# A change to a kernel

A Trainium2 kernel in raw Bass. Each change is traced through the code before it is run; then its result is given, and at the end why.

## The inputs

From the reference program:

~~~python
D_MODEL = 2048
BATCH = 1
SEQ = 256
DEPTH = 2
CHUNK = 64
N_A_LAYERS = DEPTH // 2
N_B_LAYERS = DEPTH - N_A_LAYERS
MEM_LEN = 256
MEM_HEADS = 4
MEM_WIDTH = D_MODEL // 4
MEM_HEAD_DIM = MEM_WIDTH // MEM_HEADS
MAIN_WIDTH = D_MODEL - MEM_WIDTH
SSM_HEAD_DIM = 64
SSM_HEADS = MAIN_WIDTH // SSM_HEAD_DIM
SSM_GROUPS = 4
SSM_STATE = 128
CONV_WIDTH = 4
SSM_CONV_DIM = MAIN_WIDTH + 2 * SSM_GROUPS * SSM_STATE
IN_A_WIDTH = MAIN_WIDTH + SSM_CONV_DIM + SSM_HEADS + MEM_WIDTH
DT_MIN = 1e-3
DT_MAX = 1e-1
ATTN_HEAD_DIM = 64
ATTN_HEADS = MAIN_WIDTH // ATTN_HEAD_DIM
KV_HEADS = 4
WINDOW = 128
WINDOW_CHUNKS = WINDOW // CHUNK
ROPE_THETA = 10000.0
IN_B_WIDTH = MAIN_WIDTH + MEM_WIDTH
KV_WIDTH = 2 * KV_HEADS * ATTN_HEAD_DIM
PEER_HEADS = 8
PEER_KEYS = 128
PEER_EXPERTS = PEER_KEYS * PEER_KEYS
PEER_QUERY_DIM = 128
PEER_TOPK = 16
PEER_BLOCK = 128
DEEPNORM_ALPHA = (2.0 * DEPTH) ** 0.25
DEEPNORM_BETA = (8.0 * DEPTH) ** -0.25
LN_EPS = 1e-5
RMS_EPS = 1e-5
~~~

The reference program's inputs, by name, type and shape:

~~~text
x: float32 [1, 256, 2048]
mem: float32 [1, 256, 2048]
positions: int32 [1, 256]
w_in_a: float32 [1, 2048, 4632]
conv_w: float32 [1, 4, 2560]
conv_b: float32 [1, 2560]
dt_bias: float32 [1, 24]
a_log: float32 [1, 24]
d_skip: float32 [1, 24]
ssm_norm_g: float32 [1, 1536]
w_kv_shared: float32 [2048, 512]
w_in_b: float32 [1, 2048, 2048]
attn_sinks: float32 [1, 24]
w_mem_kv: float32 [2, 2048, 1024]
w_out: float32 [2, 2048, 2048]
ln_g: float32 [2, 2, 2048]
ln_b: float32 [2, 2, 2048]
peer_wq: float32 [2, 2048, 1024]
peer_subkeys: float32 [2, 8, 2, 128, 64]
peer_u: float32 [2, 16384, 2048]
peer_v: float32 [2, 16384, 2048]
~~~

## The kernel

This version passes the check below. Parts that the changes do not touch are left out, as marked.

~~~python
import itertools
import concourse.bass as bass
from concourse import mybir
F32 = mybir.dt.float32
F32R = mybir.dt.float32r
U32 = mybir.dt.uint32
I32 = mybir.dt.int32
BF16 = mybir.dt.bfloat16
ALU = mybir.AluOpType
ACT = mybir.ActivationFunctionType
AX = mybir.AxisListType
P = 128
TOK = 256
NT = TOK // P
D = 2048
KC = D // P
PC = D // 2
RING = 4
QX = 4
CQ = KC // QX
# ... lines 21 to 31 left out
PEER_H = 8
KEYS = 128
TOPK = 16
UNITS = NT * PEER_H
# ... lines 36 to 41 left out
S_MEM, S_INA, S_OUT, S_WQ, S_EXP, S_INB = 16, 36, KC, PEER_H, KEYS, 20
# ... lines 43 to 57 left out
T_U0 = T_WQ0 + S_WQ
T_INB = T_U0 + S_EXP
T_WQ1 = T_INB + S_INB
T_U1 = T_WQ1 + S_WQ
# ... lines 62 to 73 left out
NS = 64
ND = TOK - NS
PAIRS = PEER_H * TOPK // 2
SLOTS = 3
BODY = 4
TRIPS_E = S_EXP // BODY
HEAD_TRIPS = 16
REP_TRIP = 7
WIDE = 8
SPREAD0, SPREAD_END = HEAD_TRIPS * BODY // WIDE, S_EXP // WIDE
QUADS = ND // 4
Q_TRIP = QUADS // (SPREAD_END - SPREAD0)
# ... lines 86 to 91 stand in the diff
assert sum(map(sum, UNIT_LOWS)) == 2 * (HEAD_TRIPS - 1) * BODY
assert sum(map(sum, UNIT_DOTS)) + len(DOT_PIECE) * (SPREAD_END - SPREAD0) == PAIRS
ACC_FROM, ACC_TO = 2, 119
class Chain:
    def __init__(self, eng, sem, settled=None):
        self.settled = settled
        self.eng, self.sem, self.n, self.loop = eng, sem, 0, None
# ... lines 99 to 124 left out
def build(nc, dram):
    ctxs = []
    def sem(name):
        c = nc.semaphore(name)
        ctxs.append(c)
        return c.__enter__()
# ... lines 131 to 142 left out
    xh, xl = xx[:, :, 0, :], xx[:, :, 1, :]
# ... lines 144 to 146 left out
    hring = sb("hring", [P, BODY, ND], F32)
    act_at = at[0]
    act_t = sb("act_t", [P, 2, ND], F32)
    act = sb("act", [P, 2, 2 * TOK], F32R)
    act_l, act_h = act[:, :, 0:TOK], act[:, :, TOK:2 * TOK]
    ffn_dup, ffn_l, ffn_h = act[:, :, 0:NS], act[:, :, NS:NS + ND], act[:, :, NS + ND:NS + 2 * ND]
# ... lines 153 to 160 left out
    hid = sb("hid", [P, PAIRS], F32)
    ident_r = sb("ident_r", [P, P], F32R)[:, :]
# ... lines 163 to 165 left out
    def A(off, *shape, dt=F32):
        n = 1
        for k in shape:
            n *= k
        assert off + n <= S_EXP * TOK
        v = arena[:, off:off + n]
        if dt is not F32:
            v = v.bitcast(dt)
        names = "abcd"[:len(shape)]
        if len(shape) == 1:
            return v
        return v.rearrange(f"p ({' '.join(names)}) -> p {' '.join(names)}",
                           **{c: k for c, k in zip(names[1:], shape[1:])})
    psc = nc.psum_tensor("ps", [P, 8, 512], F32)
    ctxs.append(psc)
    ps = psc.__enter__()
# ... lines 182 to 199 left out
    dtw_f = nc.alloc_sbuf_tensor_at("dtw_r", [P, (KC + 2) * 2 * SSM_HEADS], F32R, offset=arena_at + 4 * 31488)
# ... lines 201 to 208 left out
    vn1 = A(22672, NT, TOK)
# ... lines 210 to 213 left out
    ang = A(25872, 6, TOK)
    kvt_all = A(0, S_MEM, TOK)
    vn_spill = A(4096, 2, 512)
    xn = A(0, NT, D)
# ... lines 218 to 241 stand in the diff
    gate_s = sel_t[:, 0, 0:PAIRS]
    raw_full = [sem(f"raw_full{j}") for j in range(RING)]
    hi_ready, lo_ready, piece_used = sem("hi_ready"), sem("lo_ready"), sem("piece_used")
    evac_done, cross_out, fold_done = sem("evac_done"), sem("cross_out"), sem("fold_done")
# ... lines 246 to 252 left out
        sem(n) for n in ("dt_ready", "dtx_ready", "dte_ready", "dtl_in", "dtl_ready"))
# ... lines 254 to 265 left out
    acth_ready, actl_ready, act_ready = sem("acth_ready"), sem("actl_ready"), sem("act_ready")
    ident_ready = sem("ident_ready")
    var_ready, std_ready, rstd_ready = sem("var_ready"), sem("std_ready"), sem("rstd_ready")
    xn0_ready, xn1_ready = sem("xn0_ready"), sem("xn1_ready")
    xtr_ready, xta_ready = sem("xtr_ready"), sem("xta_ready")
    xtd_ready = sem("xtd_ready")
# ... lines 272 to 278 stand in the diff
    rot_ready, rope_done, kdup_ready, kdup_evac = (sem(n) for n in ("rot_ready", "rope_done", "kdup_ready", "kdup_evac"))
    vtr1_ready, vn1_ready = sem("vtr1_ready"), sem("vn1_ready")
    out_done = sem("out_done")
    xr_ready, xr_evac = sem("xr_ready"), sem("xr_evac")
# ... lines 283 to 285 left out
    gs_ready, hid_ready, hidg_ready = sem("gs_ready"), sem("hid_ready"), sem("hidg_ready")
    low_moved, up_moved = sem("low_moved"), sem("up_moved")
    dup_ready, xz_ready = sem("dup_ready"), sem("xz_ready")
# ... lines 289 to 291 left out
    h_dram, spill = dram["h"], dram["spill"]
# ... lines 293 to 297 left out
    def _(sp):
        def piece(src, row, p, j, first=False):
            if not first:
                sp.wait_ge(lo_ready, p - (RING - 1))
            sp.dma_start(raw[:, j, :], src[row, :, :]).then_inc(raw_full[j], 16)
# ... lines 303 to 312 left out
        for dst, name in ((ident_in, "ident"), (iota, "iota"), (par[:, 0:C_COLS], "cols")):
            sp.dma_start(dst, dram[name]).then_inc(consts_in, 16)
        sp.dma_start(par[:, C_COLS:R_EPS], dram["rows"].partition_broadcast(P)).then_inc(consts_in, 16)
        sp.dma_start(lcon[:, 0:2, :], dram["tri"]).then_inc(l0_in, 16)
        sp.dma_start(dtw[:, :, :], dram["dtw"]).then_inc(l0_in, 16)
        stream(w_in, RING, RING, 2 * S_MEM - RING)
        for q in range(QX):
            sp.wait_ge(x_ready, q + 1)
            load_x("xT", q)
        sp.wait_ge(vn_ready, 4)
        sp.dma_start(spill[:, 0:1024], kvt_all[:, 8:12, :]).then_inc(spill_done, 16)
        sp.dma_start(spill[:, 1024:2048], vn_spill[:, :, :]).then_inc(spill_done, 16)
        stream(w_in, P_INA, P_INA, 2 * (S_INA + S_OUT + S_WQ))
        def experts(layer, u0, v0):
            row0 = layer * 2 * S_EXP
            sp.wait_ge(x_ready, QX * (3 if layer == 0 else 5))
            sp.dma_start(subk[:, :, :], dram["subk"][layer, :, :, :]).then_inc(subk_in, 16)
            sp.dma_start(rep, dram["rep"]).then_inc(subk_in, 16)
            def v_piece(k, n, j):
                sp.wait_ge(lo_ready, k * 2 + (v0 + n - (RING - 1)))
                sp.dma_start(raw[:, j, :], v_in[k + (layer * S_EXP + n // 2), :, n % 2, :]).then_inc(raw_full[j], 16)
# ... lines 334 to 366 stand in the diff
        sp.wait_ge(x_ready, QX * 4)
        sp.dma_start(rcon[:, :, :], dram["rcon"]).then_inc(l1_in, 16)
        sp.dma_start(posi, dram["pos"].partition_broadcast(P)).then_inc(l1_in, 16)
        sp.wait_ge(spill_done, 32)
        sp.dma_start(kvt[:, 0:4, :], spill[:, 0:1024]).then_inc(l1_in, 16)
        sp.dma_start(vn[:, :, :], spill[:, 1024:2048]).then_inc(l1_in, 16)
        stream(w_in, P_INB - 4 * S_EXP + RING, P_INB + RING, 2 * (S_INB + S_OUT + S_WQ) - RING)
        experts(1, P_U1, P_V1)
        for q in range(QX):
            sp.wait_ge(xta_ready, 3 * 8 + 2 * (q + 1))
            sp.wait_ge(xtd_ready, 3 * 8 + 2 * (q + 1))
            sp.dma_start(dram["out"][:, q * CQ:(q + 1) * CQ, :], xt[:, q * CQ:(q + 1) * CQ, :]).then_inc(out_done, 16)
        sp.wait_ge(out_done, 16 * QX)
    @block.scalar
    def _(act):
        own = Chain(act, act_own)
        def hi(p, j, first=False):
# ... lines 384 to 388 left out
            nc.scalar.activation(wh[:, j, :], raw[:, j, :], ACT.Copy).then_inc(hi_ready, 1)
# ... lines 390 to 394 left out
        def t_stage(p0, t0, n, evac, lead_first=False, done=0):
            def close(k, bank, *pieces):
# ... lines 397 to 399 left out
                act.wait_ge(fold_done, k + (t0 + 1))
# ... lines 401 to 410 left out
        def take_side(p0, k, bank, n=TOK):
            act.wait_ge(piece_used, k * 2 + (p0 + 2))
            nc.scalar.activation(cross[:, 0:n], ps[:, bank, n:2 * n], ACT.Copy).then_inc(cross_out, 1)
        def copy_out(dst):
            def evac(k, bank):
                nc.scalar.activation(dst(k), ps[:, bank, 0:TOK], ACT.Copy).then_inc(evac_done, 1)
            return evac
        def n_stage(p0, n, source):
            with act.Fori(0, n // 2) as i:
                for s in range(2):
                    for e in range(2):
                        hi(i * RING + (p0 + 2 * s + e), 2 * s + e)
                    nc.scalar.activation(act_h[:, s, :], source(i, s), ACT.Copy).then_inc(acth_ready, 1)
        def split_input(n):
            for q in range(QX):
                act.wait_ge(memx_in[q], 16 * (n + 1))
                nc.scalar.activation(xh[:, q * CQ:(q + 1) * CQ, :], in_raw[:, q * CQ:(q + 1) * CQ, :],
                                     ACT.Copy).then_inc(xh_ready, 1)
        def attention(layer):
# ... lines 430 to 443 left out
            for i in range(len(groups) + 3):
                if i < len(groups):
                    exps(i, groups[i][0])
                if 0 <= i - 2 < len(groups):
# ... lines 448 to 451 left out
                    nc.scalar.activation(pt[:, g % 2, :, :, :], ps[:, 4:6, :].rearrange("p a (b c) -> p a b c", b=2),
                                         ACT.Copy).then_inc(pt_evac, 1)
                if 0 <= i - 3 < len(groups):
# ... lines 455 to 460 left out
                    else:
                        nc.scalar.activation(cat[:, MC + 2 * c:MC + 2 * c + 2, :],
                                             ps[:, 6 + g % 2, :].rearrange("p (a b) -> p a b", a=2),
                                             ACT.Copy, scale=1.0 / ALPHA).then_inc(o_evac, 1)
        def norm(n, p_end, p_next):
            if n < 3:
                ahead(p_next)
            if n % 2:
                for half in range(2):
                    act.wait_ge(piece_used, p_end - 1 + half)
                    nc.scalar.activation(y_tile[NS:P, half * PC:(half + 1) * PC],
                                         ps[0:NS, 2 * half:2 * half + 2, :].rearrange("p a b -> p (a b)"),
                                         ACT.Copy).then_inc(up_moved, 1)
# ... lines 474 to 482 left out
            for q in range(QX):
                b = 2 * q
                act.wait_ge(xtr_ready, 8 * n + b + 1)
                for c in (2 * b, 2 * b + 1):
                    gain, shift = C_LN + 2 * n * KC + c, C_LN + (2 * n + 1) * KC + c
# ... lines 488 to 490 left out
                if n < 3:
                    act.wait_ge(xta_ready, 8 * n + 2 * (q + 1))
                    act.wait_ge(xtd_ready, 8 * n + 2 * (q + 1))
                    nc.scalar.activation(xh[:, q * CQ:(q + 1) * CQ, :], xt[:, q * CQ:(q + 1) * CQ, :],
                                         ACT.Copy).then_inc(xh_ready, 1)
        def experts(layer, u0, v0, t0):
# ... lines 497 to 510 stand in the diff
                nc.scalar.activation(sel[:, 2, :], sel[:, 2, :], ACT.Exp).then_inc(ge_ready, 1)
            def trip(i, slabs, first=False, spread=False, spread_first=False, exp_at=None, final=False):
                for s in range(slabs):
                    if s == exp_at:
                        softmax_exp()
                    ahead = [] if final and s == slabs - 1 else [2 * s + 2, 2 * s + 3]
                    if first and s == 0:
                        ahead = [0, 1, 2, 3]
                    else:
                        take_side(u0, i * slabs + (s - 1), (s - 1) % 2, ND)
                    for n in ahead[:-1]:
                        hi(i * (2 * slabs) + (u0 + n), n % RING)
                    if not (first and s == 0):
                        gelu(i * slabs + (s - 1), s - 1)
                    for n in ahead[-1:]:
# ... lines 526 to 534 stand in the diff
                nc.scalar.activation(xrep[:, b * 512:(b + 1) * 512], ps[:, 2 + b, :], ACT.Copy).then_inc(xr_evac, 1)
            with act.Fori(1, HEAD_TRIPS - 1) as i:
                trip(i, BODY)
            trip(HEAD_TRIPS - 1, BODY, exp_at=2)
            for w in range(2):
                act.wait_ge(selt_ready, layer * 3 + w + 1)
                nc.scalar.activation(sel_t[:, w, :], ps[:, 2 + w, NS:TOK], ACT.Copy).then_inc(selt_evac, 1)
            for i in range(SPREAD0, SPREAD_END):
# ... lines 543 to 565 stand in the diff
        nc.scalar.activation(dtw_r[:, 0:KC, 0, :], dtw[:, :, :], ACT.Copy).then_inc(dtwh_ready, 1)
        nc.scalar.activation(dtw_r[:, KC:KC + 2, 0, :], dtw[:, 0:2, :], ACT.Copy).then_inc(dtwh_ready, 1)
        nc.scalar.activation(dtw_r[:, KC:KC + 2, 1, :], dtw[:, 0:2, :], ACT.Copy).then_inc(dtwh_ready, 1)
        for n in range(4):
            act.wait_ge(vtr_ready, n + 1)
            dst = vn[:, n, :] if n < 2 else vn_spill[:, n - 2, :]
            nc.scalar.activation(dst, ps[:, 2 + n, :], ACT.Copy).then_inc(vn_ready, 1)
        nc.scalar.activation(kvt[:, 0:4, :], kvt_all[:, 0:4, :], ACT.Copy).then_inc(vn_ready, 1)
# ... lines 574 to 587 left out
        nc.scalar.activation(adt_r[:, 0, :], dts[:, 6, :], ACT.Copy).then_inc(adth_ready, 1)
        for g in range(GROUPS):
            act.wait_ge(cb_ready, g + 1)
            nc.scalar.activation(cbm[:, g, P:2 * P], ps[:, 2 + g, P:2 * P], ACT.Copy).then_inc(cbo_ready, 1)
        act.wait_ge(evac_done, T_INA + S_INA)
# ... lines 593 to 628 left out
        for k in range(KV_HEADS):
            act.wait_ge(kdup_ready, k + 1)
            nc.scalar.activation(kdup[:, k, :], ps[:, 2 + k, 0:TOK], ACT.Copy).then_inc(kdup_evac, 1)
        act.wait_ge(vtr1_ready, 1)
        nc.scalar.activation(vn1[:, :, :], ps[:, 6, :].rearrange("p (a b) -> p a b", a=2), ACT.Copy).then_inc(vn1_ready, 1)
# ... lines 634 to 641 left out
    def _(pe):
        def mm(out, lhs, rhs, start, stop, **kw):
            return nc.tensor.matmul(out, lhs, rhs, start=start, stop=stop, **kw)
        def fold(slab, par_, t0=0):
# ... lines 646 to 648 left out
        def slab_t(piece, slab, par_, s4, first=False, x_from=None, then=None, lone=False, t0=0):
            if not first:
                pe.wait_ge(evac_done, slab - 1)
# ... lines 652 to 669 left out
        def t_stage(p0, t0, n, x_count):
# ... lines 671 to 676 left out
            with pe.Fori(1, n // 2) as i:
                for s in range(2):
                    slab_t(i * RING + (p0 + 2 * s), i * 2 + (t0 + s), s, s)
            fold(t0 + n - 1, 1)
        def slab_n(piece, chunk, s):
            pe.wait_ge(actl_ready, chunk + 1)
            for e in range(2):
                j = 2 * s + e
                pe.wait_ge(lo_ready, piece + (e + 1))
                for t in range(NT):
                    a_h, a_l = (a[:, s, t * P:(t + 1) * P] for a in (act_h, act_l))
                    for q in range(2):
                        out = ps[:, 4 * t + 2 * e + q, :]
                        w_hi, w_lo = (w[:, j, q * 512:(q + 1) * 512] for w in (wh, wl))
                        mm(out, a_h, w_hi, False, False, skip_group_check=True)
                        mm(out, a_h, w_lo, False, False, skip_group_check=True)
                    for q in range(2):
# ... lines 694 to 708 stand in the diff
        def slab_v(piece, chunk, dup, s):
            pe.wait_ge(actl_ready, chunk + 1)
            pe.wait_ge(dup_ready, dup)
            both, a_h, a_l = act[:, s, 0:2 * NS], ffn_h[:, s, NS:ND], ffn_l[:, s, NS:ND]
            for e in range(2):
                j = 2 * s + e
                pe.wait_ge(lo_ready, piece + (e + 1))
                for q in range(2):
                    w_hi, w_lo = (w[:, j, q * 512:(q + 1) * 512] for w in (wh, wl))
                    split, whole = ps[:, 2 * e + q, :], ps[:, 4 + 2 * e + q, :]
                    mm(split, both, w_hi, False, False, skip_group_check=True)
                    mm(split, both, w_lo, False, False, skip_group_check=True)
                    mm(whole, a_h, w_hi, False, False, skip_group_check=True)
                    mm(whole, a_h, w_lo, False, False, skip_group_check=True)
# ... lines 723 to 729 stand in the diff
        def to_dims(n):
            pe.wait_ge(xn0_ready, 2 * n + 1)
            pe.wait_ge(xn1_ready, 2 * n + 1)
            for b in range(8):
# ... lines 734 to 737 left out
                for c in range(2):
                    for t in range(NT):
# ... lines 740 to 792 left out
        def experts(layer, u0, v0, t0):
            pe.wait_ge(subk_in, 32 * (layer + 1))
            pe.wait_ge(evac_done, t0)
            for b in range(UNITS // 4):
                if b == 3:
                    pe.wait_ge(sc_evac, 4 * layer + 1)
                for u4 in range(4):
                    u = 4 * b + u4
                    t, h = u // PEER_H, u % PEER_H
                    for half in range(2):
                        rows = slice(64 * half, 64 * half + 64)
                        last = mm(ps[:, 2 + 2 * (b % 3) + half, u4 * P:(u4 + 1) * P],
                                  qt[rows, h, t * P:(t + 1) * P], subk[rows, h, :], True, True)
                last.then_inc(sc_ready, 1)
            def spread(q):
# ... lines 808 to 813 stand in the diff
                last.then_inc(g_ready, 1)
            def trip(i, slabs, first=False, spreads=False):
                for s in range(slabs):
                    then = None
                    if spreads:
                        def then(e, s=s):
                            if 2 * s + e in Q_PIECE:
                                spread((i - SPREAD0) * Q_TRIP + Q_PIECE.index(2 * s + e))
                    slab_t(i * (2 * slabs) + (u0 + 2 * s), i * slabs + (t0 + s), s % 2, s, then=then,
                           lone=first and s == 0, t0=NS)
            def replicate(values):
                mm(ps[:, 7, 0:P], rep, values, True, True).then_inc(rep_ready, 1)
            trip(0, BODY, first=True)
            pe.wait_ge(sc_evac, 4 * (layer + 1))
            for b in range(4):
                for c in range(4):
                    for r in range(2):
                        last = mm(ps[r * NS:(r + 1) * NS, 2 + b, c * P:(c + 1) * P], xt[:, 4 * b + c, 0:NS], ident,
                                  True, True)
                last.then_inc(xr_ready, 1)
            with pe.Fori(1, REP_TRIP) as i:
                trip(i, BODY)
            pe.wait_ge(sidx_ready, layer + 1)
            replicate(idx_f)
            with pe.Fori(REP_TRIP, HEAD_TRIPS) as i:
                trip(i, BODY)
            pe.wait_ge(sel_ready, layer + 1)
            pe.wait_ge(xr_evac, 4 * (layer + 1))
            for w in range(3):
                for t in range(NT):
                    last = nc.tensor.transpose(ps[:, (2, 3, 6)[w], t * P:(t + 1) * P], sel[:, w, t * P:(t + 1) * P],
                                               ident)
                last.then_inc(selt_ready, 1)
            pe.wait_ge(idx_ready, layer + 1)
# ... lines 848 to 858 stand in the diff
        pe.wait_ge(evac_done, T_MEM + S_MEM)
        for n in range(4):
            for h in range(MEM_HEADS):
                last = nc.tensor.transpose(ps[:, 2 + n, h * P:(h + 1) * P],
                                           kvt_all[:, 8 * (n // 2) + 4 + h, (n % 2) * P:(n % 2 + 1) * P], ident)
            last.then_inc(vtr_ready, 1)
        pe.wait_ge(dtw_ready, 1)
        for c in range(KC):
# ... lines 867 to 869 left out
            mm(ps[:, 6, 0:TOK], w, xh[:, c, :], c == 0, False)
            last = mm(ps[:, 6, 0:TOK], w, xl[:, c, :], False, c == KC - 1)
# ... lines 872 to 874 left out
        for t in range(NT):
# ... lines 876 to 881 left out
        mm(ps[:, 6, 64:88], strict, dts[:, 6, 0:24], True, True).then_inc(cs_ready, 1)
        pe.wait_ge(silu_done, 1)
        for g in range(GROUPS):
            b_t, c_t = xc[:, MC + g, :], xc[:, MC + GROUPS + g, :]
            mm(ps[:, 2 + g, 0:TOK], b_t[:, 0:P], c_t, True, True)
            mm(ps[:, 2 + g, TOK:TOK + P], b_t[:, P:TOK], c_t[:, P:TOK], True, True).then_inc(cb_ready, 1)
        pe.wait_ge(silu_done, 2)
        pe.wait_ge(evac_done, T_INA + S_INA)
# ... lines 890 to 900 left out
        def rows(h):
            if h >= 2:
                pe.wait_ge(ex_ready, h - 1)
            bank = ps[:, 6 + h % 2, :]
# ... lines 905 to 909 left out
            mm(bank[:, 2 * P:3 * P], ident_b, later_b, False, True, skip_group_check=True).then_inc(row_ready, 1)
# ... lines 911 to 941 left out
        pe.wait_ge(evac_done, T_INB + S_INB)
        for n in range(14):
# ... lines 944 to 946 left out
            mm(ps[:, n % 2, 0:TOK], rcon[:, 0, :], proj1[:, c, :], True, True).then_inc(rot_ready, 1)
        for k in range(KV_HEADS):
            pe.wait_ge(rope_done, 2)
            mm(ps[:, 2 + k, 0:TOK], rcon[:, 1 + k % 2, :], proj1[:, k // 2, :], True, True).then_inc(kdup_ready, 1)
# ... lines 951 to 966 left out
    def _(pool):
# ... lines 968 to 973 left out
        for layer in range(2):
            base = 2 * PAIRS * layer
            pool.wait_ge(evac_done, (T_U0, T_U1)[layer])
            nc.gpsimd.memset(xx[:, :, :, 0:NS].bitcast(F32), 0.0).then_inc(xz_ready, 1)
            pool.wait_ge(xz_ready, layer + 1)
# ... lines 979 to 981 left out
            for j in range(PAIRS):
                gather(v_rows, base + PAIRS + j, j)
                if j == SLOTS - 1:
                    pool.wait_ge(slot_free, base + PAIRS)
                    nc.gpsimd.memset(vacc[NS:P, :], 0.0).then_inc(vacc_ready, 1)
                    pool.wait_ge(vacc_ready, layer + 1)
    @block.vector
    def _(dve):
# ... lines 990 to 1007 left out
        def low_quarter(src, n, q):
            part = slice(q * CQ, (q + 1) * CQ)
# ... lines 1010 to 1012 left out
        def act_low(src, chunk, low_of, high_of):
            dve.wait_ge(acth_ready, chunk + 1)
            v.tensor_tensor(low_of, src, high_of.bitcast(F32), ALU.subtract).then_inc(actl_ready, 1)
# ... lines 1016 to 1021 left out
        def attention(layer):
            n0, groups = ATT0[layer], ATT[layer]
            def top(g):
                swa, c = groups[g]
                s, bank = (n0 + g) % 3, 2 * ((n0 + g) % 2)
# ... lines 1027 to 1045 left out
                v.tensor_scalar(negm, mx, -1.0, None, ALU.mult).then_inc(negm_ready, 1)
            def normalise(g):
# ... lines 1048 to 1055 left out
                v.tensor_tensor(ssb[:, s, :, :], ssb[:, s, :, :], den.unsqueeze(2).broadcast_to([P, 4, TOK]),
                                ALU.mult).then_inc(pn_ready, 1)
# ... lines 1058 to 1069 left out
        def norm(n, p_end, p_next):
# ... lines 1071 to 1092 left out
            v.tensor_scalar(lnmv[:, :, 5:6], lnmv[:, :, 0:1], -1.0, None, ALU.mult).then_inc(var_ready, 1)
# ... lines 1094 to 1099 left out
            v.tensor_tensor(lnmv[:, :, 4:5], lnmv[:, :, 5:6], lnmv[:, :, 3:4], ALU.mult).then_inc(rstd_ready, 1)
            for b in (0, 2):
                v.tensor_scalar(xn[:, 1, b * 512:(b + 2) * 512], ps[:, 4 + b:6 + b, :].rearrange("p a b -> p (a b)"),
                                lnmv[:, 1, 0:1], lnmv[:, 1, 3:4], ALU.subtract, ALU.mult).then_inc(xn1_ready, 1)
            for q in range(QX):
                b = 2 * q + 1
                dve.wait_ge(xtr_ready, 8 * n + b + 1)
                for c in (2 * b, 2 * b + 1):
                    gain, shift = C_LN + 2 * n * KC + c, C_LN + (2 * n + 1) * KC + c
                    v.tensor_scalar(xt[:, c, :], ps[:, b, (c % 2) * TOK:(c % 2 + 1) * TOK], par[:, gain:gain + 1],
                                    par[:, shift:shift + 1], ALU.mult, ALU.add).then_inc(xtd_ready, 1)
# ... lines 1111 to 1114 left out
        def experts(layer, u0, v0, c0):
            for b in range(UNITS // 4):
                dve.wait_ge(sc_ready, 4 * layer + b + 1)
                bank = 2 + 2 * (b % 3)
                v.tensor_copy(sc[:, 4 * b:4 * b + 4, :, :].rearrange("p u t k -> p t u k"),
                              ps[:, bank:bank + 2, :].rearrange("p t (u k) -> p t u k", u=4)).then_inc(sc_evac, 1)
# ... lines 1121 to 1132 left out
            def dot():
# ... lines 1134 to 1137 left out
                v.scalar_tensor_tensor(out=rows_u, in0=rows_u, scalar=1.0, in1=xrep, op0=ALU.mult, op1=ALU.mult,
                                       accum_out=hid[:, j:j + 1]).then_inc(slot_free, 1)
            def unit(i):
# ... lines 1141 to 1193 left out
                if head:
# ... lines 1195 to 1197 left out
                    if i == PEER_H:
                        v.scalar_tensor_tensor(out=idx_f, in0=sel[:, 0, 0:P], scalar=float(KEYS), in1=sel[:, 1, 0:P],
                                               op0=ALU.mult, op1=ALU.add).then_inc(sidx_ready, 1)
# ... lines 1201 to 1203 left out
            for i in range(UNITS + 1):
                if i == PEER_H + 2:
# ... lines 1206 to 1208 left out
                    own.mark(v.tensor_scalar(idx[0:NS, :], ps[0:NS, 7, 0:PAIRS], float(layer * KEYS * KEYS), None, ALU.add))
                    own.sync()
                    v.tensor_scalar(idx[NS:P, :], ps[NS:P, 7, PAIRS:2 * PAIRS], float(layer * KEYS * KEYS), None,
# ... lines 1212 to 1214 left out
            v.tensor_copy(gsm[:, 0, 0:1], iota[:, 0:1]).then_inc(gd_ready, 1)
            low(1)
            dve.wait_ge(ge_ready, layer + 1)
            gates = sel[:, 2, :].rearrange("p (u k) -> p u k", k=TOPK)
            own.mark(v.tensor_reduce(gsm[:, 0, :], gates, AX.X, ALU.add))
            low(1)
            own.sync()
            own.link(v.tensor_scalar(gsm[:, 0, :], gsm[:, 0, :], ALPHA, None, ALU.mult))
            own.mark(v.reciprocal(gsm[:, 1, :], gsm[:, 0, :]))
            low(1)
# ... lines 1225 to 1232 stand in the diff
                                         sel_t[:, :, quad].unsqueeze(3).broadcast_to([P, 2, 4, P]), ALU.is_equal))
# ... lines 1234 to 1239 stand in the diff
                    if i == 0 and n == 1:
                        dve.wait_ge(selt_evac, 2 * layer + 2)
                        dve.wait_ge(selt_ready, 3 * layer + 3)
                    if n + 1 in Q_PIECE:
                        spread(i * Q_TRIP + Q_PIECE.index(n + 1))
                    if n in DOT_PIECE:
                        dot()
            assert next(at_piece) == 2 * S_EXP and next(at_dot) == PAIRS
            dve.wait_ge(slot_free, PAIRS * (2 * layer + 1))
            v.tensor_copy(gsm_s, iota[:, 0:1]).then_inc(hid_ready, 1)
            dve.wait_ge(rep_ready, 2 * layer + 2)
            dve.wait_ge(hot_ready, (layer + 1) * QUADS)
# ... lines 1252 to 1269 stand in the diff
                    own.link(v.tensor_tensor(hid[:, :], hid[:, :], gate_s, ALU.mult))
                    dve.wait_ge(vacc_ready, layer + 1)
                due = min(PAIRS, max(0, k + 1 - ACC_FROM) * PAIRS // (ACC_TO - ACC_FROM + 1))
                for j in range(done, due):
# ... lines 1274 to 1276 left out
                    v.scalar_tensor_tensor(out=vacc, in0=rows_v, scalar=hid[:, j:j + 1], in1=vacc,
                                           op0=ALU.mult, op1=ALU.add).then_inc(slot_free, 1)
# ... lines 1279 to 1286 left out
        v.tensor_copy(ident_r, ident_in).then_inc(ident_ready, 1)
# ... lines 1288 to 1291 left out
        v.tensor_tensor(dtw_r[:, 0:KC, 1, :], dtw[:, :, :], dtw_r[:, 0:KC, 0, :].bitcast(F32), ALU.subtract).then_inc(dtw_ready, 1)
# ... lines 1293 to 1316 left out
        with dve.Fori(0, 4) as i:
            own.enter(i, 0, FIVE * CONV_W)
            dve.wait_ge(evac_done, i * FIVE + (T_INA + FIVE))
# ... lines 1320 to 1344 left out
        for g in range(GROUPS):
            dve.wait_ge(cbo_ready, g + 1)
            v.tensor_tensor(cbm[:, g, :].rearrange("p (a b) -> p a b", a=3)[:, 0:3:2, :],
                            ps[:, 2 + g, 0:384].rearrange("p (a b) -> p a b", a=3)[:, 0:3:2, :],
                            lcon[:, 0, :].unsqueeze(1).broadcast_to([P, 2, P]), ALU.mult).then_inc(cbm_ready, 1)
# ... lines 1350 to 1369 left out
        def gate_y(c):
# ... lines 1371 to 1374 left out
            v.tensor_tensor(cat[:, c, :], cat[:, c, :], proj[:, XBC_C + c, LPAD:LPAD + TOK],
                            ALU.mult).then_inc(y_done, 1)
        for h in range(SSM_HEADS):
# ... lines 1378 to 1382 left out
            v.tensor_tensor(mt[:, s, :], ex[:, s, :], cbm[:, h // 6, :], ALU.mult).then_inc(m_ready, 1)
# ... lines 1384 to 1424 left out
        dve.wait_ge(evac_done, T_INB + S_INB)
# ... lines 1426 to 1464 left out
def kernel(x, mem, positions, w_in_a, conv_w, conv_b, dt_bias, a_log, d_skip, ssm_norm_g, w_kv_shared, w_in_b,
# ... lines 1466 to 1511 left out
    for k, a in arrays.items():
        dram[k[3:]] = nc.dram_tensor(k, a.shape, mybir.dt.from_np(a.dtype), kind="ExternalInput").ap()
    dram["out"] = nc.dram_tensor("out_x", (P, KC, TOK), F32, kind="ExternalOutput").ap()
    dram["h"] = nc.dram_tensor("h_scratch", (S_EXP, P, ND), F32, kind="Internal").ap()
    dram["spill"] = nc.dram_tensor("kv_scratch", (P, 2048), F32, kind="Internal").ap()
# ... lines 1517 to 1520 left out
~~~

## The check

Each version is built for the chip and then run in the instruction-level simulator with its race detector on. The run must end, and the outputs must be finite and agree with the reference within bounds. A version can fail by a data race, a semaphore race, a deadlock, NaN or inf, wrong values, a read of memory that it has not written, or a refusal by the build. The simulator fills memory that was never written with NaN and refuses most reads of bytes that still belong to an earlier tile. The race detector takes semaphore waits and drains, with what follows from them, as order. Queue order serves between TensorE's matmuls and transposes, except in the row-tile case below; on another engine it does not order a compute instruction's write after an earlier compute instruction's read, whatever the distance. It also counts as data races, when nothing orders them, two engines on one PSUM bank and 32-partition quadrant, reads included; two matmuls from different row tiles of one tiling mode into one bank and quadrant; and two Pool instructions in which different Q7 cores both read or both write the same 16 partitions, the cores being counted from each operand's start partition. A wait on an engine's compute instruction covers its earlier compute instructions. Most reads of SBUF or PSUM bytes last written under another tensor's name are refused, padding included.

## Change 1, to the kernel above

~~~diff
--- before.py
+++ after.py
@@ -86,6 +86,7 @@
 Q_PIECE = (2, 4, 7, 10, 12, 15)
 DOT_PIECE = (2, 5, 8, 10, 13, 15)
 HOUT = 2
+KEPT = HEAD_TRIPS * BODY
 assert Q_TRIP == len(Q_PIECE) and QUADS * 4 == ND
 UNIT_LOWS = [(1, 1, 1, 1, 1, 1, 0)] * PEER_H + [(1, 1, 1, 1, 1, 2, 1), (1, 2, 1, 2, 1, 2, 1)] * (PEER_H // 2)
 UNIT_DOTS = [(0,) * 7] * (PEER_H + 2) + [(0, 0, 0, 0, 0, 0, 1)] + [(0, 0, 1, 0, 1, 0, 1)] * 5
@@ -218,24 +219,25 @@
     xt = A(4096, KC, TOK)
     lnst = A(20200, NT, 4, 6)
     lnmv = A(20300, NT, 8)
-    sc = A(0, UNITS, 2, KEYS)
     qt = A(8192, PEER_H, TOK)
     subk = A(10240, PEER_H, KEYS)
-    sw = A(11264, 2, 2, KEYS)
-    top_v = A(11776, 2, TOPK)
-    top_i = A(11808, 2, TOPK, dt=U32)
-    top_f = A(11840, 2, TOPK)
-    cand = A(11872, 2, TOPK, TOPK)
-    best_v = A(12384, TOPK)
-    best_i = A(12400, 3, TOPK, dt=U32)
-    best_f = A(12448, 2, TOPK)
-    pick = A(12480, 2 * TOPK, TOPK)
-    sel = A(12992, 3, UNITS * TOPK)
-    gsm = A(13760, 2, UNITS)
+    sc = A(12288, UNITS, 2, KEYS)
+    sw = A(16384, 2, 2, KEYS)
+    top_v = A(16896, 2, TOPK)
+    top_i = A(16928, 2, TOPK, dt=U32)
+    top_f = A(16960, 2, TOPK)
+    cand = A(16992, 2, TOPK, TOPK)
+    best_v = A(17504, TOPK)
+    best_i = A(17520, 3, TOPK, dt=U32)
+    best_f = A(17568, 2, TOPK)
+    pick = A(17600, 2 * TOPK, TOPK)
+    sel = A(18112, 3, UNITS * TOPK)
+    gsm = A(18880, 2, UNITS)
     gsm_s = par[:, R_EPS + 1:R_EPS + 2]
-    gate_of = A(0, KEYS, ND)
-    rep = A(13800, P)
-    idx_f = A(13952, P)
+    rep = A(18944, P)
+    idx_f = A(19072, P)
+    h_kept = A(0, KEPT, ND)
+    gate_of = A(KEPT * ND, S_EXP - KEPT, ND)
     gbuf = [A(S_EXP * ND + j * D, D) for j in range(SLOTS)]
     xrep = A(S_EXP * ND + SLOTS * D, D)
     vacc, y_tile, low_t = xrep, xrep, gbuf[0]
@@ -272,7 +274,7 @@
     sc_ready, sc_evac = sem("sc_ready"), sem("sc_evac")
     gd_ready, ge_ready, sel_ready, selt_ready, selt_evac = (
         sem(n) for n in ("gd_ready", "ge_ready", "sel_ready", "selt_ready", "selt_evac"))
-    hot_ready, g_ready, g_evac = sem("hot_ready"), sem("g_ready"), sem("g_evac")
+    hot_ready, g_ready, g_evac, g_mul = (sem(n) for n in ("hot_ready", "g_ready", "g_evac", "g_mul"))
     h_stored = [sem(f"h_stored{j}") for j in range(HOUT)]
     h_loaded = [sem(f"h_loaded{j}") for j in range(BODY)]
     trig_in, trig_ready, cossin_ready = sem("trig_in"), sem("trig_ready"), sem("cossin_ready")
@@ -334,33 +336,35 @@
             def store(k, j):
                 sp.wait_ge(evac_done, k + ((T_U0, T_U1)[layer] + 1))
                 sp.dma_start(h_dram[k, :, :], hring[:, j % HOUT, :]).then_inc(h_stored[j % HOUT], 16)
-            def u_trip(i, first):
+            def u_trip(i, stored=()):
                 for j in range(BODY):
                     for n in (2 * j, 2 * j + 1):
                         piece(u_in, i * (2 * BODY) + (row0 + n), i * (2 * BODY) + (u0 + n), n % RING)
-                    if not first or j == BODY - 1:
+                    if j in stored:
                         store(i * BODY + (j - 3), j + 1)
-            u_trip(0, True)
-            with sp.Fori(1, TRIPS_E) as i:
-                u_trip(i, False)
+            with sp.Fori(0, HEAD_TRIPS) as i:
+                u_trip(i)
+            u_trip(HEAD_TRIPS, stored=(3,))
+            with sp.Fori(HEAD_TRIPS + 1, TRIPS_E) as i:
+                u_trip(i, stored=range(BODY))
             for k in range(S_EXP - 3, S_EXP):
                 store(k, k)
-            for n in range(RING):
-                v_piece(0, n, n)
-            for j in range(HOUT):
-                sp.wait_ge(h_stored[j], 16 * (layer + 1) * (S_EXP // HOUT))
-            for j in range(BODY):
-                sp.dma_start(hring[:, j, :], h_dram[j, :, :]).then_inc(h_loaded[j], 16)
-            for n in range(RING, 2 * BODY):
-                v_piece(0, n, n % RING)
-            def v_trip(i):
+            def v_trip(i, loaded=False):
                 for j in range(BODY):
-                    sp.wait_ge(act_ready, i * BODY + (layer * S_EXP + j - BODY + 1))
-                    sp.dma_start(hring[:, j, :], h_dram[i * BODY + j, :, :]).then_inc(h_loaded[j], 16)
+                    if loaded:
+                        sp.wait_ge(act_ready, i * BODY + (layer * (S_EXP - KEPT) - KEPT + j - BODY + 1))
+                        sp.dma_start(hring[:, j, :], h_dram[i * BODY + j, :, :]).then_inc(h_loaded[j], 16)
                     for n in (2 * j, 2 * j + 1):
                         v_piece(i * BODY, n, n % RING)
-            with sp.Fori(1, S_EXP // BODY) as i:
+            v_trip(0)
+            for j in range(HOUT):
+                sp.wait_ge(h_stored[j], 16 * (layer + 1) * ((S_EXP - KEPT) // HOUT))
+            for j in range(BODY):
+                sp.dma_start(hring[:, j, :], h_dram[KEPT + j, :, :]).then_inc(h_loaded[j], 16)
+            with sp.Fori(1, HEAD_TRIPS + 1) as i:
                 v_trip(i)
+            with sp.Fori(HEAD_TRIPS + 1, TRIPS_E) as i:
+                v_trip(i, loaded=True)
         experts(0, P_U0, P_V0)
         for j in range(RING):
             piece(w_in, P_INB - 4 * S_EXP + j, P_INB + j, j)
@@ -497,14 +501,17 @@
             def gelu(k, j):
                 j %= 2
                 act.wait_ge(fold_done, k + (t0 + 1))
-                stores = (k - j) * (16 // HOUT) + layer * 16 * (S_EXP // HOUT)
-                if not (isinstance(k, int) and stores == 0):
-                    act.wait_ge(h_stored[j], stores)
-                nc.scalar.activation(hring[:, j, :], ps[:, j, 0:ND], ACT.Gelu).then_inc(evac_done, 1)
-            def gates_out(q, k):
+                kept = not isinstance(k, int) or k < KEPT
+                if not kept:
+                    stores = layer * ((S_EXP - KEPT) // HOUT) + (k - KEPT) // HOUT
+                    if stores:
+                        act.wait_ge(h_stored[j], 16 * stores)
+                nc.scalar.activation(h_kept[:, k, :] if kept else hring[:, j, :], ps[:, j, 0:ND],
+                                     ACT.Gelu).then_inc(evac_done, 1)
+            def gates_out(q):
                 act.wait_ge(g_ready, q + (layer * QUADS + 1))
-                nc.scalar.activation(gate_of[:, :, bass.ds(q * 4, 4)].rearrange("p i t -> p t i"),
-                                     ps[:, 2 + k % 4, :].rearrange("p (t i) -> p t i", t=4),
+                nc.scalar.activation(gate_of[:, :, 4 * q:4 * q + 4].rearrange("p i t -> p t i"),
+                                     ps[:, 2 + q % 4, :].rearrange("p (t i) -> p t i", t=4)[:, :, KEPT:],
                                      ACT.Copy).then_inc(g_evac, 1)
             def softmax_exp():
                 act.wait_ge(gd_ready, layer + 1)
@@ -526,9 +533,9 @@
                         hi(i * (2 * slabs) + (u0 + n), n % RING)
                     for k in range(Q_TRIP) if spread else ():
                         if Q_PIECE[k] // 2 + 1 == s:
-                            gates_out((i - SPREAD0) * Q_TRIP + k, 2 * (i % 2) + k)
+                            gates_out((i - SPREAD0) * Q_TRIP + k)
                     if spread and s == 0 and not spread_first:
-                        gates_out((i - SPREAD0) * Q_TRIP - 1, 2 * ((i + 1) % 2) + Q_TRIP - 1)
+                        gates_out((i - SPREAD0) * Q_TRIP - 1)
             trip(0, BODY, first=True)
             for b in range(4):
                 act.wait_ge(xr_ready, 4 * layer + b + 1)
@@ -543,23 +550,31 @@
                 trip(i, WIDE, spread=True, spread_first=i == SPREAD0, final=i == SPREAD_END - 1)
             take_side(u0, S_EXP - 1, 1, ND)
             gelu(S_EXP - 1, S_EXP - 1)
-            gates_out(QUADS - 1, QUADS - 1)
-            act.wait_ge(hid_ready, layer + 1)
-            nc.scalar.activation(hid[:, :], hid[:, :], ACT.Gelu).then_inc(hidg_ready, 1)
-            def v_trip(i):
+            gates_out(QUADS - 1)
+            def v_trip(i, kept):
                 for s in range(2):
                     for e in range(2):
                         hi(i * RING + (v0 + 2 * s + e), 2 * s + e)
-                    act.wait_ge(act_ready, i * 2 + (layer * S_EXP + s + 1))
-                    nc.scalar.activation(ffn_h[:, s, :], act_t[:, s, :], ACT.Copy).then_inc(acth_ready, 1)
-                    nc.scalar.activation(ffn_dup[:, s, :], act_t[:, s, 0:NS], ACT.Copy).then_inc(dup_ready, 1)
+                    if kept:
+                        source = h_kept[:, i * 2 + s, :]
+                    else:
+                        act.wait_ge(act_ready, i * 2 + (layer * (S_EXP - KEPT) - KEPT + s + 1))
+                        source = act_t[:, s, :]
+                    nc.scalar.activation(ffn_h[:, s, :], source, ACT.Copy).then_inc(acth_ready, 1)
+                    nc.scalar.activation(ffn_dup[:, s, :], source[:, 0:NS], ACT.Copy).then_inc(dup_ready, 1)
+            act.wait_ge(g_mul, QUADS * (layer + 1))
+            v_trip(0, True)
+            act.wait_ge(hid_ready, layer + 1)
+            nc.scalar.activation(hid[:, :], hid[:, :], ACT.Gelu).then_inc(hidg_ready, 1)
             last = S_EXP // 2 - 2
-            with act.Fori(0, last) as i:
-                v_trip(i)
+            with act.Fori(1, KEPT // 2) as i:
+                v_trip(i, True)
+            with act.Fori(KEPT // 2, last) as i:
+                v_trip(i, False)
             act.wait_ge(slot_free, 2 * PAIRS * (layer + 1))
             nc.scalar.activation(low_t[0:NS, :], vacc[NS:P, :], ACT.Copy).then_inc(low_moved, 1)
             for i in range(last, S_EXP // 2):
-                v_trip(i)
+                v_trip(i, False)
         split_input(0)
         t_stage(P_MEM, T_MEM, S_MEM, copy_out(lambda k: kvt_all[:, k, :]), lead_first=True)
         act.wait_ge(l0_in, 32)
@@ -694,15 +709,16 @@
                         last = mm(ps[:, 4 * t + 2 * e + q, :], a_l, wh[:, j, q * 512:(q + 1) * 512], False, False,
                                   skip_group_check=True)
                 last.then_inc(piece_used, 1)
-        def inject():
-            for t in range(NT):
-                for c in range(KC):
-                    out = ps[:, 4 * t + c // 4, (c % 4) * P:(c % 4 + 1) * P]
-                    x_h, x_l = (x[:, c, t * P:(t + 1) * P] for x in (xh, xl))
-                    mm(out, x_h, ident_r, c % 4 == 0, False, skip_group_check=True)
-                    mm(out, x_l, ident_r, False, False, skip_group_check=True)
+        def inject(bank):
+            t = bank // 4
+            for k in range(4):
+                out = ps[:, bank, k * P:(k + 1) * P]
+                x_h, x_l = (x[:, bank % 4 * 4 + k, t * P:(t + 1) * P] for x in (xh, xl))
+                mm(out, x_h, ident_r, k == 0, False, skip_group_check=True)
+                mm(out, x_l, ident_r, False, False, skip_group_check=True)
         def n_stage(k, p0, c0, n):
-            inject()
+            for bank in range(8):
+                inject(bank)
             with pe.Fori(0, n // 2) as i:
                 for s in range(2):
                     slab_n(i * RING + (p0 + 2 * s), i * 2 + (c0 + s), s)
@@ -723,7 +739,6 @@
                     last = mm(whole, a_l, w_hi, False, False, skip_group_check=True)
                 last.then_inc(piece_used, 1)
         def v_stage(layer, p0, c0):
-            inject()
             with pe.Fori(0, S_EXP // 2) as i:
                 for s in range(2):
                     slab_v(i * RING + (p0 + 2 * s), i * 2 + (c0 + s), i * 2 + (layer * S_EXP + s + 1), s)
@@ -808,6 +823,7 @@
                 pe.wait_ge(hot_ready, q + (layer * QUADS + 1))
                 if layer or q >= 4:
                     pe.wait_ge(g_evac, q + (layer * QUADS - 3))
+                    pe.wait_ge(g_mul, q + (layer * QUADS - 3))
                 for t in range(4):
                     last = mm(ps[:, 2 + q % 4, t * P:(t + 1) * P], hot[:, q % 2, 1, t, :], hot[:, q % 2, 0, t, :],
                               True, True)
@@ -848,11 +864,19 @@
             replicate(sel[:, 2, 0:P])
             for i in range(SPREAD0, SPREAD_END):
                 trip(i, WIDE, spreads=True)
+            pe.wait_ge(xz_ready, layer + 1)
+            pe.wait_ge(gs_ready, layer + 1)
+            inject(7)
+            inject(6)
+            pe.wait_ge(evac_done, t0 + S_EXP - 1)
+            inject(0)
             fold(t0 + S_EXP - 1, 1, NS)
+            for q in range(QUADS - 4, QUADS):
+                pe.wait_ge(g_evac, layer * QUADS + q + 1)
+                pe.wait_ge(g_mul, layer * QUADS + q + 1)
+                inject(2 + q % 4)
             pe.wait_ge(evac_done, t0 + S_EXP)
-            pe.wait_ge(g_evac, (layer + 1) * QUADS)
-            pe.wait_ge(gs_ready, layer + 1)
-            pe.wait_ge(xz_ready, layer + 1)
+            inject(1)
             v_stage(layer, v0, (layer + 1) * S_OUT + layer * S_EXP)
         pe.wait_ge(consts_in, 64)
         t_stage(P_MEM, T_MEM, S_MEM, 1)
@@ -1225,8 +1249,15 @@
             own.sync()
             v.tensor_tensor(gates, gates, gsm[:, 1, :].unsqueeze(2).broadcast_to([P, UNITS, TOPK]),
                             ALU.mult).then_inc(sel_ready, 1)
+            def gate_kept(q):
+                dve.wait_ge(g_evac, q + (layer * QUADS + 1))
+                if q == 0:
+                    dve.wait_ge(evac_done, (T_U0, T_U1)[layer] + KEPT)
+                part = h_kept[:, :, 4 * q:4 * q + 4].rearrange("p i t -> p t i")
+                v.tensor_tensor(part, part, ps[:, 2 + q % 4, :].rearrange("p (t i) -> p t i", t=4)[:, :, 0:KEPT],
+                                ALU.mult).then_inc(g_mul, 1)
             def spread(q):
-                if layer or q >= 2:
+                if q >= 2:
                     dve.wait_ge(g_ready, q + (layer * QUADS - 1))
                 quad = slice(4 * q, 4 * q + 4)
                 own.link(v.tensor_tensor(hot[:, q % 2], iota.unsqueeze(1).unsqueeze(1).broadcast_to([P, 2, 4, P]),
@@ -1234,6 +1265,8 @@
                 row1 = hot[:, q % 2, 0]
                 gate = ps[:, 6, NS + 4 * q:NS + 4 * q + 4].unsqueeze(2).broadcast_to([P, 4, P])
                 v.tensor_tensor(row1, row1, gate, ALU.mult).then_inc(hot_ready, 1)
+                if q >= 3:
+                    gate_kept(q - 3)
             for i in range(SPREAD_END - SPREAD0):
                 for n in range(2 * WIDE):
                     low(1)
@@ -1252,18 +1285,25 @@
             own.mark(v.tensor_copy(gate_s[0:NS, :], ps[0:NS, 7, 0:PAIRS]))
             own.sync()
             v.tensor_copy(gate_s[NS:P, :], ps[NS:P, 7, PAIRS:2 * PAIRS]).then_inc(gs_ready, 1)
+            for q in range(QUADS - 3, QUADS):
+                gate_kept(q)
             dve.wait_ge(g_evac, (layer + 1) * QUADS)
+            dve.wait_ge(g_mul, (layer + 1) * QUADS)
             done = 0
             for k in range(S_EXP):
                 s = k % 2
-                n = layer * S_EXP + k
-                dve.wait_ge(h_loaded[k % BODY], 16 * (n // BODY + 1))
-                dve.wait_ge(actl_ready, c0 + k - 1)
-                v.tensor_tensor(act_t[:, s, :], hring[:, k % BODY, :], gate_of[:, k, :], ALU.mult).then_inc(act_ready, 1)
+                n = layer * (S_EXP - KEPT) + k - KEPT
+                source = h_kept[:, k, :] if k < KEPT else act_t[:, s, :]
+                if k >= KEPT:
+                    dve.wait_ge(h_loaded[k % BODY], 16 * (n // BODY + 1))
+                    dve.wait_ge(actl_ready, c0 + k - 1)
+                    v.tensor_tensor(source, hring[:, k % BODY, :], gate_of[:, k - KEPT, :],
+                                    ALU.mult).then_inc(act_ready, 1)
                 for e in range(2):
                     lo(v0 + 2 * k + e, (2 * k + e) % RING)
-                dve.wait_ge(act_ready, n + 1)
-                act_low(act_t[:, s, :], c0 + k, ffn_l[:, s, :], ffn_h[:, s, :])
+                if k >= KEPT:
+                    dve.wait_ge(act_ready, n + 1)
+                act_low(source, c0 + k, ffn_l[:, s, :], ffn_h[:, s, :])
                 if k == ACC_FROM:
                     dve.wait_ge(hidg_ready, layer + 1)
                     dve.wait_ge(gs_ready, layer + 1)
~~~

### Trace

1. Hunks in order.
- `KEPT = 64`.
- Arena: `sc` moves to 12288..16384, the small tiles to 16384..19200. `h_kept = A(0, 64, 192)` covers 0..12288, `gate_of` covers 12288..24576.
- New semaphore `g_mul`.
- SP: stores only slabs 64..127 and loads only those; `h_stored` and `act_ready` counts use 64 per layer.
- ACT `gelu`: k < 64 writes `h_kept`, later k writes `hring`. `gates_out` copies columns `KEPT:` of bank `2 + q % 4`.
- ACT `v_trip` gets a kept form; wait on `g_mul`; the `hid` Gelu moves after trip 0.
- PE `inject(bank)` works per bank and leaves `v_stage`; PE `spread` also waits on `g_mul`; the injects go at the end of the u stage.
- DVE `gate_kept` reads banks 2..5 and updates `h_kept`; the `g_ready` guard becomes `q >= 2`; the v loop gets a kept form.

2. Does `h_kept` overwrite live data? It covers `xt` (4096..8192, slabs 21..42), `qt` (8192..10240, slabs 42..53) and `subk` (10240..11264, slabs 53..58).
- The readers of `qt` and `subk` are the PE score matmuls, issued before `trip(0)`.
- `gelu(k)` waits `fold_done >= k + t0 + 1`, and `fold` is a PE instruction of a later slab. A wait on it covers the earlier matmuls.
- PE reads `xt[:, 4*b+c, 0:NS]` after trip 0. ACT waits `xr_ready` for all four b before `Fori(1, ...)`, so slab 21 is written afterwards.
- Earlier DVE and ACT readers of `xt` (the splits into `xh` and `xl`) precede the wq stage's matmuls, which precede these folds.
- Slabs 0..20 cover `xn`, read by PE in `to_dims`, also earlier on PE.
All four overlaps close.

3. Is `gate_of` written over live selection data? The first `gates_out(0)` waits `g_ready`, which follows `hot_ready`. That follows DVE's waits on `selt_evac` and `selt_ready`, so the transposes of `sel` are done. `replicate(sel[:, 2, 0:P])` reads `rep` and `sel` on PE before the first PE `spread`, so `g_ready` covers it too. DVE's selection work precedes the instruction that raises `hot_ready`. Ordered.

4. `kept = not isinstance(k, int) or k < KEPT`.
- The ACT loop runs i = 1..14 with symbolic k from 3 to 58, all kept.
- Trip 15 gives k = 59..62, and i = SPREAD0 = 8, s = 0 gives k = 63, kept.
- k = 64 writes `hring[0]` with stores = 0. k = 66 waits `h_stored[0] >= 16`, the store of slab 64.
- Layer 1, k = 64 waits for 32 stores. DVE's layer-0 reads of `hring` precede DVE's layer-1 `lo_ready` increments, which PE needs before the fold.

5. SP stores.
- `u_trip(16, stored=(3,))` stores k = 64 with slot 4 % 2 = 0.
- i = 17 stores 65 (slot 1), 66, 67, 68. i = 31 ends at 124, and the tail adds 125..127.
- That is 32 per slot, matching `16 * (layer+1) * 32`.
- Store 64 now follows pieces 134 and 135 and waits for `evac_done` of slab 64, the same lag of three slabs as in the rest of the loop, and `gelu(64)` needs no later piece.

6. SP v stage. `v_trip(0)` issues pieces 0..7 before the loads. Piece 7 waits `lo_ready >= v0 + 4`, so DVE must reach k = 1 of its v loop. That needs `g_mul` complete and ACT's `hi` of trip 0, but no `h_loaded`. Loads 64..67 follow the `h_stored` waits. Trip 17, j = 0 waits `act_ready >= 68 - 64 - 4 + 1 = 1`, the product of slab 64, then refills slot 0 with slab 68. DVE at k = 64 has n = 0 and waits 16; at k = 68 it waits 32; layer 1 starts at n = 64 and waits 272, after 16 loads per slot in layer 0. The counts agree.

7. Is there a cycle through `g_mul`? QUADS = 48, Q_TRIP = 6. DVE calls `spread(k)` after `low` at n = Q_PIECE[k] − 1 and then `gate_kept(k − 3)`, which waits `g_evac >= q + 1`. ACT issues `gates_out(k)` at the end of s = Q_PIECE[k]//2 + 1, that is s = 2, 3, 4, 6, 7, and k = 5 at s = 0 of the next trip. By then ACT has issued `hi` up to 2s + 3. The line references below are pieces within a trip.
- `spread(3)` at n = 9 needs `gates_out(0)` (s = 2, hi ≤ 7): behind DVE.
- `spread(4)` at n = 11 needs s = 3; `spread(5)` at n = 14 needs s = 4 (hi ≤ 11).
- Next trip, `spread(0)` at n = 1 needs k = 3 (s = 6 of the prior trip).
- Next trip, `spread(1)` at n = 3 needs k = 4 (s = 7, hi up to piece 1 of the new trip).
- Next trip, `spread(2)` at n = 6 needs k = 5 (s = 0, hi ≤ 3).
Each of these depends only on pieces DVE has already lowered. PE `spread(q)` waits `g_mul >= q − 3`, meaning `gate_kept(q − 4)`, which DVE issues inside `spread(q − 1)`, before `hot_ready` for q. No cycle. The wait `evac_done >= T_U + 64` needs `gelu(63)` at s = 0, long met.

8. Bank collisions on banks 2..5. For one q, PE writes, ACT reads after `g_ready`, DVE reads after `g_evac`, and PE rewrites after both `g_evac` and `g_mul`. The Trainium skill's page "PSUM — Partial Sum Buffer" states that two engines on one bank and quadrant collide, reads included; here the three accesses form a chain. `tensor_tensor` has one PSUM input, which that page permits on VectorE. Shapes are [P, 4, 64] on both sides.

9. The early injects.
- Bank 7: DVE's `gate_s` copies end with `gs_ready`, waited.
- Bank 6: DVE reads it in `spread`; PE `spread(47)` waits `hot_ready` 48 earlier, and the `gs_ready` instruction also follows all of them.
- Bank 0: `evac_done >= t0 + 127` covers `gelu(126)` and the `take_side` before it. The body of `fold` and lines of `slab_t` after its `evac_done` wait are left out.
- `fold(127)` uses bank 1, and `inject(1)` waits `t0 + 128`.
- q = 44..47 map to banks 2, 3, 4, 5, each after `g_evac` and `g_mul`.
- `inject(7)` reads `xx[..., 128:256]`; banks 0..3 read the zeroed columns after `xz_ready`.
- `k == 0` carries the start flag once per bank, and the later columns overwrite cleared bits. `fold` on bank 1 leaves bank 0's bits alone.
All eight banks are seeded before `v_stage`.

10. The dropped guard for layer 1, q = 0, 1: DVE rewrites `hot` after PE's layer-0 reads. DVE has already waited `sc_ready` of layer 1, a later PE instruction, so the order holds.

11. The kept v stage. ACT waits `g_mul >= 48 * (layer+1)` before reading `h_kept`; DVE waits the same value for its own writes. `ffn_h[s]` is rewritten after `hi`, whose slot wait is left out; the earlier code leaned on it to order PE's reads of `ffn_h`, since `act_ready` followed only `actl_ready`. PE's chunk k − 2 waits `actl_ready`, so such a wait also covers DVE's read. `act_low` follows `acth_ready`. ACT at i = 32 waits `act_ready >= 1`, and at the end 62 * 2 − 64 + 1 = 61 onward: consistent.

12. The `hid` Gelu after trip 0: DVE needs `hidg_ready` at k = 2, after `act_low(2)`, which needs ACT trip 1, which follows the Gelu. `hid_ready` is raised before DVE's v loop, so nothing blocks. All arena views share one tensor name, and later overwrites of `h_kept` by `xn` follow `piece_used` of the v stage.

13. No printed line shows a fault. The riskiest new accesses are DVE's read of banks 2..5 in `gate_kept`, closed by `dve.wait_ge(g_evac, ...)` and `pe.wait_ge(g_mul, ...)`, and the kept rewrite of `ffn_h`, which rests on the wait inside `hi`. The forecast is a pass.

Verdict before the run: it passes the check (chance of passing: 70 in 100).

### Result

The version passed the check. It also gave the right result on a Trainium2 chip.

## Why change 1 passed

A near version failed with a data race:

~~~text
PsumBankConflict: PSUM bank conflict (core 0): Activation READ(ps) and the earlier DVE READ(ps) both use PSUM bank 2, partitions 0-31, and nothing orders them: the earlier instruction is DVE instruction #968 and engine Activation is only synchronized with DVE instructions through #964.
Prior Instruction I-16522 : DVE TensorTensor wait:S[evac_done]>=124 out=[dt.float32@arena_49_set:[[32768, 128], [1, 4], [192, 64]]] in=[dt.float32@arena_49_set:[[32768, 128], [1, 4], [192, 64]], dt.float32@ps_set+1024:[[4096, 128], [128, 4], [1, 64]]] op=AluOpType.mult  update:S[g_mul]++1
[cut]
~~~

From that version to this one:

~~~diff
--- before.py
+++ after.py
@@ -1251,5 +1251,5 @@
                             ALU.mult).then_inc(sel_ready, 1)
             def gate_kept(q):
-                dve.wait_ge(g_ready, q + (layer * QUADS + 1))
+                dve.wait_ge(g_evac, q + (layer * QUADS + 1))
                 if q == 0:
                     dve.wait_ge(evac_done, (T_U0, T_U1)[layer] + KEPT)
@@ -1259,5 +1259,5 @@
             def spread(q):
                 if q >= 2:
-                    gate_kept(q - 2)
+                    dve.wait_ge(g_ready, q + (layer * QUADS - 1))
                 quad = slice(4 * q, 4 * q + 4)
                 own.link(v.tensor_tensor(hot[:, q % 2], iota.unsqueeze(1).unsqueeze(1).broadcast_to([P, 2, 4, P]),
@@ -1266,4 +1266,6 @@
                 gate = ps[:, 6, NS + 4 * q:NS + 4 * q + 4].unsqueeze(2).broadcast_to([P, 4, P])
                 v.tensor_tensor(row1, row1, gate, ALU.mult).then_inc(hot_ready, 1)
+                if q >= 3:
+                    gate_kept(q - 3)
             for i in range(SPREAD_END - SPREAD0):
                 for n in range(2 * WIDE):
@@ -1284,5 +1286,5 @@
             own.sync()
             v.tensor_copy(gate_s[NS:P, :], ps[NS:P, 7, PAIRS:2 * PAIRS]).then_inc(gs_ready, 1)
-            for q in (QUADS - 2, QUADS - 1):
+            for q in range(QUADS - 3, QUADS):
                 gate_kept(q)
             dve.wait_ge(g_evac, (layer + 1) * QUADS)
~~~

The exposed place is `gate_kept`, a second reader of banks 2..5. ACT's `gates_out` reads columns `KEPT:` and DVE reads `0:KEPT` of each 128-column group in bank `2 + q % 4`. The Trainium skill's page "PSUM — Partial Sum Buffer" states that two engines on one bank and quadrant collide, read against read and on disjoint columns included. The message applies the same rule.

In the near version both readers waited on `g_ready`, and DVE at q = 0 also on `evac_done`, which `gelu(63)` raises before `gates_out(0)`; neither waited on the other, so nothing ordered them against each other. I-16522 is `gate_kept(0)`: `ps_set+1024` is bank 2 (2 × 512), `[128, 4], [1, 64]` is the `0:KEPT` slice, and it raises `g_mul`. The ACT reader is likely `gates_out(0)`.

Both reads stand in the passing kernel. `dve.wait_ge(g_evac, q + (layer * QUADS + 1))` puts DVE's read after ACT's. PE rewrites the bank four quads later, after `g_evac` and `g_mul` reach `q + (layer * QUADS - 3)`, and ACT's next read follows `g_ready`.

Moving the call to `gate_kept(q - 3)` gives ACT a longer lead; the new wait with the old lag is not run. `spread` gets its `g_ready` wait on `hot` back, which the old wait inside `gate_kept(q - 2)` had supplied, and the tail covers q = 45..47.

The trace in hindsight. Step 8 decided it: it named the bank rule and closed it with the `g_evac` wait, the line the near version lacked.

Step 2, "Slabs 0..20 cover `xn`", is false: they end at 4032, and `xn` runs to 4096, inside slab 21, which `to_dims` on PE also precedes. Step 11, "followed only `actl_ready`", is false: that product also waited on `h_loaded`.

Steps 7, 9 and 11 rested on left-out lines in `hi`, `low`, `fold` and `slab_t`; step 11 guessed what `hi` waits on. The run settles those doubts: no deadlock through `g_mul`, and no race reported on bank 0 or `ffn_h`.

To carry over. When a change adds a second engine that reads a PSUM bank and quadrant, check that one reader is ordered after the other's completion, by a wait on it, by a chain of waits through another engine, or by a drain with what follows from it. A shared wait on the matmul's semaphore orders neither, and disjoint columns do not help.
